# A change to a kernel

A Trainium2 kernel in raw Bass. Each change is traced through the code before it is run; then its result is given, and at the end why.

## The inputs

From the reference program:

~~~python
D_MODEL = 1024
BATCH = 1
SEQ = 512
DEPTH = 1
HEAD_DIM = 128
HEADS_PER_GROUP = 4
ATTN_GROUPS = ((128, 1), (512, 4), (2048, 16))
N_ATTN_GROUPS = len(ATTN_GROUPS)
ATTN_HEADS = HEADS_PER_GROUP * N_ATTN_GROUPS
ATTN_QK_WIDTH = ATTN_HEADS * HEAD_DIM
ATTN_OUT_WIDTH = HEADS_PER_GROUP * HEAD_DIM
BLOCK = 128
ROPE_THETA = 500000.0
ROPE_DIM = HEAD_DIM // 4
SSM_WIDTH = 512
SSM_GROUP = 16
SSM_GROUPS = SSM_WIDTH // SSM_GROUP
SSM_STATE = 64
DT_MIN = 0.001
DT_MAX = 0.1
D_FF = -(-8 * D_MODEL // (3 * 256)) * 256
PLE_DIM = 256
EPS = 1e-6
IN_WIDTH = 3 * ATTN_QK_WIDTH + SSM_WIDTH + 2 * D_MODEL
D_RNN = 1280
RNN_BLOCK = 64
N_RNN_BLOCKS = D_RNN // RNN_BLOCK
CONV_WIDTH = 4
LRU_C = 8.0
N_HEADS_MLA = 16
QK_NOPE = 64
QK_ROPE = 32
V_HEAD = 64
Q_LORA = 384
KV_LORA = 256
ROPE_THETA_2 = 10000.0
Q_BLOCK = 128
D_FF_2 = 2816
FFN_CONV = 3
D_IN = D_RNN + Q_LORA + KV_LORA + QK_ROPE + 2 * D_MODEL
_drawn_inputs = setup_inputs
def setup_inputs(seed=0):
    out = dict(first_inputs(seed))
    for name, value in second_inputs(seed + 1).items():
        if name != "x":
            out[name + "_2"] = value
    return out
def setup_inputs(seed=0):
    import zlib
    import numpy as np
    out = dict(_drawn_inputs(seed))
    spreads = {}
    factors = {'g_mix': 4.196,
     'a_re': 64.0,
     'a_im': 3.316,
     'log_dt': 3.399,
     'b_re': 4.681,
     'b_im': 4.644,
     'c_re': 4.599,
     'c_im': 4.662,
     'b_ada_2': 3.9,
     'norm1_g_2': 8.0,
     'conv_b_2': 7.179,
     'b_gate_a_2': 64.0,
     'b_gate_x_2': 59.294,
     'q_norm_g_2': 8.0,
     'w_uq_2': 2.888,
     'kv_norm_g_2': 8.0,
     'norm2_g_2': 8.0,
     'ffn_conv_b_2': 34.467,
     'final_g_2': 7.57}
    for name, (base, spread) in spreads.items():
        noise = np.random.default_rng([zlib.crc32(name.encode()), seed]).standard_normal(out[name].shape)
        drawn = base * np.exp(spread * noise) if base else spread * noise
        out[name] = __import__('jax').numpy.asarray(drawn.astype(out[name].dtype))
    for name, factor in factors.items():
        out[name] = (out[name] * factor).astype(out[name].dtype)
    return out
~~~

## The kernel

This version passes the check below. Parts that the changes do not touch are left out, as marked.

~~~python
import math
from contextlib import ExitStack
import numpy as np
import concourse.bass as bass
from concourse import mybir
F32 = mybir.dt.float32
F32R = mybir.dt.float32r
BF16 = mybir.dt.bfloat16
I32 = mybir.dt.int32
ALU = mybir.AluOpType
ACT = mybir.ActivationFunctionType
AX = mybir.AxisListType.X
ADD, SUB, MUL, MAX, MIN = ALU.add, ALU.subtract, ALU.mult, ALU.max, ALU.min
T = 512
CB = 8
W = CB * 128
NRAW, NHL = 4, 3
# ... lines 18 to 25 left out
SMALL = [("g_mix", 8), ("g_ffn", 8), ("g_final", 8), ("n1", 8), ("n2", 8), ("gf2", 8), ("b_ada", 48),
# ... lines 27 to 34 left out
NSMALL = _o
HALF, S_N1, S_N2, S_GF = 94, 32, 40, 48
ST_M, ST_D, ST_1, ST_2, ST_R1, ST_R12, ST_V2, ST_K, ST_Q, ST_N3, ST_F, ST_SP, ST_MM, ST_MD = (
    0, 48, 96, 100, 104, 108, 112, 116, 120, 124, 128, 132, 202, 218)
SHARED = {}
for _sem, _kinds in {
        "copied": "hi_a u_raw rb_sb bT ple lat grnn uv_a gmla rows_sb sel_r vn T y4 brep qn q_sb kn k_sb v_sb raw rawb raw2 rawb2 gs fin_a kr_a",
        "sigmoids": "gate gsig gb_s pg_s lru_r lru_i grnn_s gmla_s",
# ... lines 43 to 49 stand in the diff
        "roped": "ropes ropeq ropek",
        "ssm_dve": "ssm_t scan yt lam",
        "turned": "bTp vtr ptr0 ptr1 rows otr"}.items():
    for _kind in _kinds.split():
        SHARED[_kind] = _sem
class Counts:
    def __init__(self, nc, ctx):
        self.nc, self.ctx = nc, ctx
# ... lines 58 to 63 left out
    def sig(self, kind, *key, by=1):
        name = SHARED.get(kind, kind)
        n = self.total.get(name, 0) + by
        self.total[name] = n
        if (kind,) + key in self.value:
            raise ValueError(f"{kind} {key} twice")
        self.value[(kind,) + key] = n
        return self.sem(kind), by
    def at(self, kind, *key):
        if self.known is None:
            return self.sem(kind), 1
        return self.sem(kind), self.known[(kind,) + key]
    def start(self):
        self.known, self.value, self.total = self.value, {}, {}
class Dry:
# ... lines 79 to 82 left out
    tensor_tensor_scan = stream_shuffle = reciprocal = dma_start = op
X_RAW = range(51, 59)
XG, RBS = [(22, 23), (24, 25), (26, 27), (28, 29), (67, 68), (69, 70), (71, 72), (73, 74)], 66
# ... lines 86 to 99 left out
GATE = [57, 53, 77, 55, 56, 76, 59, 60, 61, 62, 58, 79, 51, 52, 75, 54]
SIG, NORMED = (43, 44), (42, 43, 44)
HS = range(34, 42)
# ... lines 103 to 113 left out
QL, KL = [(49, 50), (30, 31), (72, 73)], [(32, 33), (47, 48)]
# ... lines 115 to 121 left out
ACTS2 = [(42 + 2 * m, 43 + 2 * m) for m in range(11)]
XS = [(20, 21), (22, 23), (24, 25), (26, 27), (28, 29), (42, 43), (44, 45), (46, 47)]
XS2 = [(16, 17), (18, 19), (20, 21), (22, 23), (27, 28), (29, 30), (31, 32), (42, 43)]
OG, OT = range(0, 8), range(8, 16)
# ... lines 126 to 135 left out
def program(nc, blocks, wst, xT, pT, small, consts, pos1, pos2, cT, wadaT, bcmp, ccmp, gblk, spare, spare2, us, ys, shd, out):
    ctx = ExitStack()
    with ctx:
        def sb(name, shape, dt=F32):
            return ctx.enter_context(nc.sbuf_tensor(name, shape, dt))
        raw = sb("raw", [128, NRAW * W])
        whi = sb("whi", [128, NHL * W], F32R)
        wlo = sb("wlo", [128, NHL * W], F32R)
        sm = sb("sm", [128, NSMALL])
        ident = sb("ident", [128, 128])
        ones = sb("ones", [128, 128])
        maskb = sb("maskb", [128, 7 * 128], BF16)
        mod = sb("mod", [128, 48])
        scl = sb("scl", [128, 96])
        stat = sb("stat", [128, 240])
# ... lines 151 to 158 left out
        B = [ctx.enter_context(nc.psum_tensor(f"bank{i}", [128, 512], F32))[:, :] for i in range(8)]
        counts = Counts(nc, ctx)
        sig, at = counts.sig, counts.at
        def now(kind):
            return counts.sem(kind), counts.total[kind]
        def F(i, n=1):
            return tf[i] if n == 1 else wide[i]
        def R(i):
            return tr[i]
        def col(name, i=0, n=1):
            return sm[:, SOFF[name] + i:SOFF[name] + i + n]
# ... lines 170 to 175 stand in the diff
            return first.get((name, m), 0) // CB
        def on_pool(c):
            return first.get(("uq", 0), 10 ** 6) // CB <= c <= first.get(("pm", 2), 0) // CB or c == first.get(("up", 0), 0) // CB + 4
        def lo_at(c):
            return at("log" if on_pool(c) else "lov", c)
        M_PREV, M_DIAG, M_BLK, M_LAST, FAR = 0, 128, 256, 896, 3.0e38
        def score_parts(g, part):
            if g:
# ... lines 184 to 188 left out
        def tensor(e):
            count = [0]
            def blk(name, k, m, bank, hi, lo, start, stop):
                n = count[0]
                count[0] += 1
                c = n // CB
                if n == 0:
                    e.wait_ge(*at("lo_a"))
                elif n % CB == 0 or n == 4:
                    e.wait_ge(*lo_at(c))
                blocks[n:n + 1] = [(name, k, m[1] if type(m) is tuple else m)]
                first.setdefault((name, m), n)
                done[name, m] = n
                o = c % NHL * W + n % CB * 128
                e.matmul(bank, whi[:, o:o + 128], hi, start=start, stop=False)
                e.matmul(bank, whi[:, o:o + 128], lo, start=False, stop=False)
                e.matmul(bank, wlo[:, o:o + 128], hi, start=False, stop=stop).then_inc(*sig("blk", n))
            def proj(name, m, bank, ops, ks=None, k0=0, need=None):
                for k in range(len(ops)) if ks is None else ks:
                    if need:
                        e.wait_ge(*at("oplo", need, k))
                    hi, lo = ops[k]
                    blk(name, k0 + k, m, bank, R(hi), R(lo), k == 0, k == len(ops) - 1)
            def proj2(a, ma, ba, b, mb, bb, ops, need, k0=0):
                for k in range(len(ops)):
                    proj(a, ma, ba, ops, [k], k0, need)
                    proj(b, mb, bb, ops, [k], k0)
            def total(name, acc, bank, last=7):
                e.wait_ge(*at("acc", name, last))
                for j in range(4):
# ... lines 219 to 235 stand in the diff
            def spread(name, dg, bank):
                e.wait_ge(*at("dg", name))
                e.matmul(bank, ones[:, :], F(dg), start=True, stop=True).then_inc(*sig("rb", name))
            def turn(bank, tile, n, kind, *key):
                for c in range(n):
                    ins = e.transpose(bank[:, c * 128:(c + 1) * 128], F(tile)[:, c * 128:(c + 1) * 128], ident[:, :])
                ins.then_inc(*sig(kind, *key))
            e.wait_ge(*at("ones"))
            for _ in range(14):
                e.matmul(B[7][:, 0:128], ones[:, :], ones[:, :], start=True, stop=True)
# ... lines 246 to 258 left out
            def score(b, part):
# ... lines 260 to 266 left out
                elif b >= 3:
# ... lines 268 to 304 left out
            def ssm_b(j):
                e.wait_ge(*at("bT", j, 1))
                e.wait_ge(*at("u4", j, 3))
                for c in range(2):
                    for k in range(4):
                        ks = slice(k * 128, (k + 1) * 128)
                        ins = e.matmul(B[5 + c][:, ks], F(BT[c])[:, ks], F(U4)[:, ks], start=True, stop=True)
                ins.then_inc(*sig("bu", j))
            def ssm_c(j):
                e.wait_ge(*at("T", j, 3))
                e.wait_ge(*at("state", j))
                for k in range(4):
                    ks, o = slice(k * 128, (k + 1) * 128), 160 * k + 32
# ... lines 318 to 332 left out
            def share(h):
# ... lines 334 to 336 left out
                for g in range(3):
                    if h:
                        e.wait_ge(*at("omul", h - 1, g))
                    e.matmul(B[2 + g], R(SELR)[0:64, h * 128:(h + 1) * 128], R(SHARE[g])[0:64, :], start=True, stop=True).then_inc(*sig("bc", h, g))
# ... lines 341 to 441 left out
            def gate_rnn(i):
# ... lines 443 to 447 left out
                for c in range(2):
                    for x in range(2):
                        of, to = slice(64 * x, 64 * x + 64), slice(64 * (x ^ c), 64 * (x ^ c) + 64)
# ... lines 451 to 485 left out
            for hf in range(2):
                bs = []
                for k in range(2):
# ... lines 489 to 498 left out
                    hi, lo = KL[k]
                    for j in range(4):
                        js = slice(j * 128, (j + 1) * 128)
# ... lines 502 to 506 left out
                        e.matmul(bs[j], R(hi)[:, js], wlo[:, o:o + 512], start=False, stop=k == 1).then_inc(*sig("blk", n + j))
# ... lines 508 to 547 left out
            def mscore(h, n):
# ... lines 549 to 563 left out
                e.matmul(bk[:, 0:w], F(QM[h % 2])[K, n * 128:(n + 1) * 128], F(KM[h % 2])[K, 0:w], start=True, stop=True,
                         skip_group_check=True).then_inc(*sig("msc", h, n))
# ... lines 566 to 577 left out
            def mtimes(h, kb):
# ... lines 579 to 585 left out
                for x in (h - 1, h):
                    rows_ = slice(64 * (x % 2), 64 * (x % 2) + 64)
                    vo = x % 8 * 64
                    e.matmul(B[7][rows_, c0:512], F(VS[x // 8][kb])[:, vo:vo + 64], F(PTM[x % 2][kb])[:, c0:512],
                             start=kb == 0, stop=True, skip_group_check=True).then_inc(*sig("mpv", x, kb))
# ... lines 591 to 676 left out
            def bank2(x, *freed_by):
                e.wait_ge(*at(*freed[-4]))
                freed.append(freed_by)
                return B[x % 4]
            freed[:] = [("gmla", 7), ("mmax", 15, 1), ("mg2_ev", 0), ("mg2_ev", 1)]
            for m in range(2, 8):
                proj("pm", m, bank2(m, "mg2_ev", m), YM)
            ba, bb = bank2(0, "h_o2", 0), bank2(1, "h_o2", 1)
            proj2("out2", 0, ba, "out2", 1, bb, NN, "mg2")
            for m in range(2, 8):
                proj("out2", m, bank2(m, "h_o2", m), NN)
            ba, bb = bank2(0, "raw2", 0), bank2(1, "raw2", 1)
# ... lines 689 to 697 left out
            for hf in range(2):
                for m in range(11 * hf if hf else 1, 11 * hf + 11):
                    ba, bb = bank2(p, "cv_g", m), bank2(p + 1, "cv_u", m)
                    p += 2
                    if m == 1:
                        proj2("up", m, ba, "up", 22 + m, bb, N1, "n3")
                    else:
                        proj("up", m, ba, N1)
                        proj("up", 22 + m, bb, N1)
                ba, bb = bank2(p, "h_dn", hf, 0), bank2(p + 1, "h_dn", hf, 1)
                for k in range(11):
# ... lines 709 to 736 stand in the diff
                for c in range(ready[0], min(b // CB + 3, NCHUNK)):
                    e.wait_ge(*at("w%d" % (c % NRAW), c))
                    if c >= NHL:
                        e.wait_ge(*at("blk", CB * (c - NHL + 1) - 1))
                    e.activation(whi[:, c % NHL * W:(c % NHL + 1) * W], raw[:, c % NRAW * W:(c % NRAW + 1) * W],
                                 ACT.Copy).then_inc(*sig("hi", c))
                    ready[0] = c + 1
            def start_of(name, m):
                prep(first.get((name, m), 0))
            def square(name, k, src, acc, tmp, scale=1.0):
                if k > 2:
                    e.wait_ge(*at("acc", name, k - 2))
                e.activation(F(acc if k == 0 else tmp[k % 2]), src, ACT.Square, scale=scale).then_inc(*sig("sq", name, k))
            e.wait_ge(*at("small"))
            e.activation(F(PP)[:, 0:16], col("ldt", 0, 16), ACT.Exp).then_inc(*sig("dt"))
            e.wait_ge(*at("sp0", "w"))
            e.activation(whi[:, 0:512], raw[:, 0:512], ACT.Copy).then_inc(*sig("hi_a"))
            for k in range(9):
                if k < 8:
                    e.wait_ge(*at("io%d" % k, 0))
                    e.activation(R(XG[k][0]), F(X_RAW[k]), ACT.Copy, scale=col("g_mix", k)).then_inc(*sig("ophi", "xg", k))
                if k == 0:
                    e.wait_ge(*at("w0", 0))
                    e.activation(whi[:, 512:W], raw[:, 512:W], ACT.Copy).then_inc(*sig("hi", 0))
# ... lines 761 to 766 left out
                if k in (2, 4, 6):
                    prep(4 * k - 2 * CB)
                if k:
                    square("n1", k - 1, F(X_RAW[k - 1]), 59, (60, 61))
            prep(3 * CB)
            def halves(name, n, w, ops, k0=0):
                for k in range(k0, n):
                    e.wait_ge(*at("w", name, k))
                    e.activation(R(ops[k][0]), F(w[k % len(w)]), ACT.Copy).then_inc(*sig("ophi", name, k))
                    if name == "n1":
                        if k in (1, 3, 4, 6):
                            u_raw((0, 0, None, 1, 2, None, 3)[k])
                        elif k in (2, 5):
                            prep((k // 3 + 4) * CB)
            def u_raw(j):
                e.wait_ge(*made("in", 36 + j))
# ... lines 783 to 793 left out
            def exps(b, part):
# ... lines 795 to 797 left out
                for n, o, w in score_parts(g, part):
                    c, m = ST_D + g * 16 + n * 4 + h, ST_M + g * 16 + n * 4 + h
                    ins = e.activation(F(PR[part])[:, o:o + w], B[2 + part][:, o:o + w], ACT.Exp, scale=-1.0,
                                       bias=stat[:, m:m + 1], accum_out=stat[:, c:c + 1])
                ins.then_inc(*sig("p", b, part))
            def gate(j):
                e.wait_ge(*made("in", 40 + j))
# ... lines 805 to 811 left out
            def attn_hi(h):
                e.wait_ge(*at("at_sum", h))
                e.activation(R(AT[h][0]), F(O[0][h]), ACT.Copy).then_inc(*sig("ophi", "at", h))
# ... lines 815 to 833 left out
            for a in range(17):
# ... lines 835 to 849 left out
                if 1 <= a <= 12:
                    d = DIL[b % 3]
                    e.wait_ge(*made("in", 24 + b % 3 * 4 + b // 3))
# ... lines 853 to 857 left out
                if a == 14:
                    for g in range(3):
                        e.wait_ge(*at("rel", g))
                        e.activation(F(ROWS[0][g])[0:4, :], F(ROWS[0][g])[0:4, :], ACT.Exp, scale=-1.0).then_inc(*sig("rex", g))
                if a == 16:
                    attn_hi(2)
                if a < 12:
                    d = DIL[a % 3]
                    start_of("in", 12 + m0)
                    e.wait_ge(*made("in", m0))
# ... lines 868 to 881 left out
                if a == 14:
                    e.wait_ge(*at("selp"))
                    e.activation(R(SELR)[0:64, :], F(SELP)[0:64, :], ACT.Copy).then_inc(*sig("sel_r"))
# ... lines 885 to 888 left out
                if a < 12:
                    start_of("in", 24 + m0)
                    e.wait_ge(*made("in", 12 + m0))
# ... lines 892 to 927 left out
            for m in range(2, 8):
                start_of("ap", m)
                if m == 2:
# ... lines 931 to 934 left out
                    for y in range(4):
                        e.wait_ge(*at("gelu", y))
                        e.activation(R(Y_OP[y][0]), F(U[y]), ACT.Copy).then_inc(*sig("ophi", "y", y))
# ... lines 938 to 1033 left out
            def lru_sigmoids(i):
# ... lines 1035 to 1037 left out
                for x in range(2):
                    to, of = slice(64 * x, 64 * x + 64), slice(64 - 64 * x, 128 - 64 * x)
# ... lines 1040 to 1052 left out
            for m in range(2, 24):
# ... lines 1054 to 1064 left out
                if m >= 17:
# ... lines 1066 to 1069 left out
                    e.wait_ge(*made("in2", 16 + i))
# ... lines 1071 to 1087 left out
                if m == 19:
                    for k in range(2):
                        e.wait_ge(*at("w", "kl", k))
                        e.activation(R(KL[k][0]), F(LAT[3 + k]), ACT.Copy).then_inc(*sig("ophi", "kl", k))
                if m == 20:
                    for k in range(3):
                        e.wait_ge(*at("w", "ql", k))
                        e.activation(R(QL[k][0]), F(LAT[k]), ACT.Copy).then_inc(*sig("ophi", "ql", k))
                if m == 21:
                    e.wait_ge(*at("kr"))
                    e.activation(F(KM[0])[64:96, :], F(KR)[64:96, :], ACT.Copy, scale=SC2)
                    e.activation(F(KM[1])[0:32, :], F(KR)[0:32, :], ACT.Copy, scale=SC2).then_inc(*sig("kr_a"))
# ... lines 1100 to 1102 left out
            e.wait_ge(*made("in2", 23))
# ... lines 1104 to 1106 left out
            for hf in range(2):
                prep(first.get(("uv", hf), 0))
                for j in range(4):
                    e.wait_ge(*made("uv", (hf, j)))
# ... lines 1111 to 1119 left out
            def pair(x, to, bank, kind, scale):
# ... lines 1121 to 1123 left out
                e.activation(F(to[x % 2])[rows_, :], bank[rows_, :], ACT.Copy, scale=scale).then_inc(*sig(kind, x))
            def q_copy(h):
                e.wait_ge(*made("uq", h // 2))
                pair(h, QM, B[0], "mq", 1.0)
            def k_copy(h):
                e.wait_ge(*made("uk", h // 2))
                pair(h, KM, B[1], "km", SC2)
            def mexp(h, n):
# ... lines 1132 to 1134 left out
                e.activation(prob(h, n), prob(h, n), ACT.Exp, scale=-1.0, bias=stat[:, ST_MM + z + n:ST_MM + z + n + 1],
                             accum_out=stat[:, ST_MD + z + n:ST_MD + z + n + 1]).then_inc(*sig("mexp", h, n))
# ... lines 1137 to 1146 left out
            def fill(n):
                f0 = fills[0]
                fills[0] += n
                for m in range(8):
                    if f0 < 8 * m + 8 <= f0 + n:
                        e.wait_ge(*made("in2", 24 + m))
                        e.activation(F(GMLA[m]), B[2], ACT.Copy).then_inc(*sig("gmla", m))
            def ym_hi(j):
                e.wait_ge(*at("mpv", 2 * j + 1, 3))
                e.activation(R(YM[j][0]), B[7], ACT.Copy).then_inc(*sig("ophi", "ym", j))
# ... lines 1157 to 1199 left out
            for m in range(8):
# ... lines 1201 to 1204 left out
                if m:
                    e.wait_ge(*at("mg2", m - 1))
                    e.activation(R(NN[m - 1][0]), F(GMLA[m - 1]), ACT.Copy).then_inc(*sig("ophi", "mg2", m - 1))
            prep(first.get(("out2", 0), 0))
            e.wait_ge(*at("mg2", 7))
            e.activation(R(NN[7][0]), F(GMLA[7]), ACT.Copy).then_inc(*sig("ophi", "mg2", 7))
            prep(first.get(("out2", 0), 0) + 8)
            for m in range(8):
                if m >= 2:
                    start_of("out2", m)
                e.wait_ge(*at("h_o2", m))
                square("n3", m, F(HS[m]), 24, (25, 26))
                e.activation(R(XS2[m][0]), F(HS[m]), ACT.Copy, scale=scl[:, S_N2 + m:S_N2 + m + 1]).then_inc(*sig("ophi", "xs2", m))
            prep(first.get(("up", 0), 0) + 16)
            for k in range(8):
                e.wait_ge(*at("w", "n3", k))
                e.activation(R(N1[k][0]), F(CU[k % 3]), ACT.Identity, bias=mod[:, 24 + k:25 + k]).then_inc(*sig("ophi", "n3", k))
                if k == 7:
                    prep(first.get(("up", 0), 0) + 24)
            for i in range(2):
                e.wait_ge(*made("up", 22 * i))
                e.activation(F(70 + i), B[i], ACT.Copy).then_inc(*sig("raw2", i))
            prep(first.get(("up", 0), 0) + 24)
            for i in range(2):
                e.wait_ge(*at("rawn2", i))
                e.activation(F(70 + i), F(70 + i), ACT.Identity, bias=stat[:, 237 + i:238 + i]).then_inc(*sig("rawb2", i))
            p = 0
            for hf in range(2):
                for m in range(11 * hf, 11 * hf + 11):
                    if m:
                        prep(first.get(("up", m), 0) + (8 if m < 4 else 0))
                    if m % 11:
                        e.wait_ge(*at("ua", m - 1))
                        e.activation(R(ACTS2[(m - 1) % 11][0]), F(CG[(m - 1) % 3]), ACT.Copy).then_inc(*sig("ophi", "ua", m - 1))
                    if m:
                        e.wait_ge(*made("up", m))
# ... lines 1241 to 1244 left out
                    e.activation(F(CG[m % 3]), B[p % 4] if m else F(70), ACT.Identity, bias=col("fcb", m), scale=col("fcw", 88 + m)).then_inc(
# ... lines 1246 to 1250 left out
                    if m:
                        e.wait_ge(*made("up", 22 + m))
                    else:
                        e.wait_ge(*at("rawb2", 1))
                    e.activation(F(CU[m % 3]), B[(p + 1) % 4] if m else F(71), ACT.Identity, bias=col("fcb", 22 + m),
                                 scale=col("fcw", 110 + m)).then_inc(*sig("cv1", m))
                    p += 2
                m = 11 * hf + 10
                prep(first.get(("dn", (hf, 0)), 0))
                e.wait_ge(*at("ua", m))
                e.activation(R(ACTS2[10][0]), F(CG[m % 3]), ACT.Copy).then_inc(*sig("ophi", "ua", m))
                prep(first.get(("dn", (hf, 0)), 0) + 16)
                p += 8
                for m in range(8):
                    if m >= 2:
                        start_of("dn", (hf, m))
# ... lines 1267 to 1282 stand in the diff
                for c in range(ready[0], min(b // CB + 3, NCHUNK)):
                    ready[0] = c + 1
                    if not on_pool(c):
                        h = c % NHL * W
                        e.wait_ge(*at("hi", c))
                        e.tensor_tensor(wlo[:, h:h + W], raw[:, c % NRAW * W:(c % NRAW + 1) * W], whi[:, h:h + W].bitcast(F32),
                                        SUB).then_inc(*sig("lov", c))
            def start_of(name, m):
# ... lines 1291 to 1294 left out
            def add_up(name, k, acc, tmp):
                e.wait_ge(*at("sq", name, k))
                if k > 1:
                    e.wait_ge(*at("acc", name, k - 1))
                e.tensor_tensor(F(acc), F(acc), F(tmp[k % 2]), ADD).then_inc(*sig("acc", name, k))
            def variance(name, bank, width, so):
                e.wait_ge(*at("tot", name))
                e.tensor_scalar(stat[:, so:so + 4], bank[:, 0:4], 1.0 / width, 1e-6, MUL, ADD).then_inc(*sig("var", name))
            def diagonal(name, so, tile):
                e.wait_ge(*at("rstd", name))
                e.tensor_tensor(F(tile).rearrange("p (j c) -> p j c", j=4), ident[:, :].unsqueeze(1).to_broadcast([128, 4, 128]),
                                stat[:, so:so + 4].unsqueeze(2).to_broadcast([128, 4, 128]), MUL).then_inc(*sig("dg", name))
            def low(name, k, src, hi, lo):
                e.wait_ge(*at("ophi", name, k))
                e.tensor_tensor(R(lo), src, R(hi).bitcast(F32), SUB).then_inc(*sig("oplo", name, k))
            def scaled(name, n, src, g, rb, w, ops, ahead=()):
                e.wait_ge(*at("rb", name))
                for k in range(n + 1):
# ... lines 1313 to 1319 left out
                    if k in ahead:
                        prep((ahead.index(k) + 4) * CB)
            def modulated(name, rb, w, ops, so, sh, ahead):
                for k in range(9):
# ... lines 1324 to 1328 left out
                    if k:
                        hi, lo = ops[k - 1]
                        e.wait_ge(*at("ophi", name, k - 1))
                        e.scalar_tensor_tensor(out=R(lo), in0=F(w[(k - 1) % 3]), scalar=mod[:, sh + k - 1:sh + k],
                                               in1=R(hi).bitcast(F32), op0=ADD, op1=SUB).then_inc(*sig("oplo", name, k - 1))
                prep(ahead)
            def sincos(kind, src, tmp):
# ... lines 1336 to 1343 left out
                e.tensor_scalar(tmp, tmp, PI_IN, -PI_IN, MIN, MAX).then_inc(*sig(kind, 1))
            e.memset(ones[:, :], 1.0).then_inc(*sig("ones"))
            e.memset(scl[:, HALF + 1:HALF + 2], 1e-6)
            e.memset(scl[:, HALF:HALF + 1], -0.5).then_inc(*sig("half"))
            pv = [F(PP)[:, 16 * i:16 * i + 16] for i in range(32)]
            dt, x_, e_, ang, tmp, sn, cs, mag, bre, bim, nr, den, zre, zim, u1, u2, _, _, nxt_r, nxt_i, mag4 = pv[:21]
# ... lines 1350 to 1352 left out
            e.tensor_tensor(wlo[:, 0:512], raw[:, 0:512], whi[:, 0:512].bitcast(F32), SUB).then_inc(*sig("lo_a"))
            for k in range(8):
                hi, lo = XG[k]
# ... lines 1356 to 1358 left out
                if k == 0:
                    e.wait_ge(*at("hi", 0))
                    e.tensor_tensor(wlo[:, 512:W], raw[:, 512:W], whi[:, 512:W].bitcast(F32), SUB).then_inc(*sig("lov", 0))
# ... lines 1362 to 1383 left out
            e.wait_ge(*at("ident"))
# ... lines 1385 to 1598 left out
            for m in range(8):
# ... lines 1600 to 1603 left out
                s, gs = F(SIG[m % 2]), F(GATE[8 + m])
# ... lines 1605 to 1619 left out
                e.tensor_tensor(F(HS[m]), F(HS[m]), B[m % 4], ADD).then_inc(*sig("h_out", m))
# ... lines 1621 to 1659 left out
            def ada(m):
# ... lines 1661 to 1666 left out
                to = F(PART)[:, m:m + 1] if m < 48 else stat[:, 187 + m:188 + m]
# ... lines 1668 to 1708 left out
                    e.tensor_tensor(F(HS[m]), F(HS[m]), B[(p + m) % 4], ADD).then_inc(*sig("h_fd", hf, m))
# ... lines 1710 to 1725 left out
            def raw_lo(name, k, ops, so):
                hi, lo = ops[k]
# ... lines 1728 to 1740 left out
                e.tensor_tensor(F(HS[m]), F(HS[m]), s, ADD).then_inc(*sig("h_pg", m))
# ... lines 1742 to 1745 left out
            e.scalar_tensor_tensor(out=F(52), in0=F(72), scalar=1e-6, in1=F(52), op0=MUL, op1=ADD).then_inc(*sig("acc", "r12", 8))
# ... lines 1747 to 1773 left out
            def x2(k):
# ... lines 1775 to 1868 left out
            def pr_out(m):
# ... lines 1870 to 1872 left out
                e.wait_ge(*made("pr", m))
# ... lines 1874 to 1877 left out
            def rope4(g):
                bank = B[0 if g else 2]
                e.wait_ge(*made("ur", g))
# ... lines 1881 to 1886 left out
            def mrope(h):
                to = slice(64, 96) if h % 2 == 0 else slice(0, 32)
# ... lines 1889 to 1892 left out
                e.tensor_tensor(F(QM[h % 2])[to, :], F(RM[0])[of, :], F(RM[1])[of, :], ADD).then_inc(*sig("mrope", h))
            def mmax(h, n):
# ... lines 1895 to 1905 left out
                e.tensor_tensor_reduce(prob(h, n), bk[:, 0:w], maskb[:, M_LAST - w:M_LAST], -1.0, FAR, ADD, MIN,
                                       stat[:, c:c + 1]).then_inc(*sig("mmax", h, n))
            def mnorm(h, n):
# ... lines 1909 to 1911 left out
                e.tensor_scalar(prob(h, n), prob(h, n), stat[:, c:c + 1], None, MUL).then_inc(*sig("mnorm", h, n))
# ... lines 1913 to 1956 left out
            for m in range(8):
# ... lines 1958 to 1961 left out
                e.wait_ge(*made("pm", m))
# ... lines 1963 to 1971 left out
            for m in range(8):
# ... lines 1973 to 1979 left out
                e.wait_ge(*made("out2", m))
                e.scalar_tensor_tensor(out=F(HS[m]), in0=B[m % 4], scalar=mod[:, 16 + m:17 + m], in1=F(HS[m]), op0=MUL,
                                       op1=ADD).then_inc(*sig("h_o2", m))
# ... lines 1983 to 1994 left out
            def conv2(t, bk, mt):
                then(e.scalar_tensor_tensor(out=F(t)[:, 1:512], in0=bk[:, 0:511], scalar=col("fcw", 44 + mt), in1=F(t)[:, 1:512],
                                            op0=MUL, op1=ADD))
                return e.scalar_tensor_tensor(out=F(t)[:, 2:512], in0=bk[:, 0:510], scalar=col("fcw", mt), in1=F(t)[:, 2:512],
                                              op0=MUL, op1=ADD)
            p = 0
            for hf in range(2):
                for m in range(11 * hf, 11 * hf + 11):
                    if m:
                        prep(first.get(("up", m), 0) + (8 if m < 4 else 0))
                    if m % 11:
                        low("ua", m - 1, F(CG[(m - 1) % 3]), *ACTS2[(m - 1) % 11])
# ... lines 2007 to 2014 left out
                    e.tensor_tensor(F(CG[m % 3]), F(CG[m % 3]), F(CU[m % 3]), MUL).then_inc(*sig("ua", m))
                    p += 2
                m = 11 * hf + 10
                prep(first.get(("dn", (hf, 0)), 0))
                low("ua", m, F(CG[m % 3]), *ACTS2[10])
                prep(first.get(("dn", (hf, 0)), 0) + 16)
                for m in range(8):
                    if m >= 2:
# ... lines 2023 to 2038 stand in the diff
                for c in range(ready[0], min(b // CB + 3, NCHUNK)):
                    ready[0] = c + 1
                    if on_pool(c):
                        h = c % NHL * W
                        e.wait_ge(*at("hi", c))
                        e.tensor_tensor(wlo[:, h:h + W], raw[:, c % NRAW * W:(c % NRAW + 1) * W], whi[:, h:h + W].bitcast(F32),
                                        SUB).then_inc(*sig("log", c))
            def start_of(name, m):
                prep(first.get((name, m), 0))
            def root(name, so):
                e.wait_ge(*at("var", name))
                st = stat[:, so:so + 4]
                e.tensor_tensor(st, st, scl[:, HALF:HALF + 1].to_broadcast([128, 4]), ALU.pow).then_inc(*sig("rstd", name))
# ... lines 2052 to 2063 left out
            def square():
                e.tensor_tensor(u1, cur_r, cur_r, MUL)
                e.tensor_tensor(u2, cur_i, cur_i, MUL)
                then(e.tensor_tensor(nxt, cur_r, cur_i, MUL))
                e.tensor_tensor(cur_r, u1, u2, SUB)
                then(e.tensor_tensor(cur_i, nxt, nxt, ADD))
# ... lines 2070 to 2163 left out
            def rotation(j):
# ... lines 2165 to 2184 left out
                e.memset(scl[:, 17:18], 0.0).then_inc(*sig("rot", j))
# ... lines 2186 to 2197 left out
            e.memset(R(SHARE[2])[0:64, :].bitcast(F32), 0.0).then_inc(*sig("share0"))
# ... lines 2199 to 2222 left out
        def sync(e):
            ready = [0]
            def chunks(n):
                for c in range(ready[0], min(n, NCHUNK)):
                    ready[0] = c + 1
                    if c >= NRAW:
                        e.wait_ge(*lo_at(c - NRAW))
                    e.dma_start(raw[:, c % NRAW * W:(c % NRAW + 1) * W], wst[c]).then_inc(*sig("w%d" % (c % NRAW), c, by=16))
# ... lines 2231 to 2234 left out
            for k in range(8):
                e.dma_start(F(X_RAW[k]), xT[k]).then_inc(*sig("io%d" % k, 0, by=16))
                if k == 0:
                    e.dma_start(raw[:, 512:W], wst[0][:, 512:W]).then_inc(*sig("w0", 0, by=16))
# ... lines 2239 to 2241 left out
            e.dma_start(ident[:, :], consts[:, 0:128]).then_inc(*sig("ident", by=16))
# ... lines 2243 to 2248 left out
            def load_shift(x, so):
                e.wait_ge(*at("mod") if x == 0 else at("ada", 49))
                e.dma_start(shd[x], mod[:, so:so + 8]).then_inc(*sig("shd", x, by=16))
# ... lines 2252 to 2287 left out
            for k in range(8):
                e.dma_start(F(HS[k]), xT[k]).then_inc(*sig("h%d" % k, 0, by=16))
            until("pp", 0)
            e.wait_ge(*made("ga", 7))
# ... lines 2292 to 2295 left out
            for m in range(51):
                if m >= 3:
# ... lines 2298 to 2300 left out
                    elif u < 26:
                        until("fd", (0, max(u - 18, 0)))
                    elif u < 45:
# ... lines 2304 to 2316 left out
            e.wait_ge(*made("fd", (1, 7)))
            for i in range(5):
                e.dma_start(F(GW[i]), gblk[i]).then_inc(*sig("gw", i, by=16))
            for k in range(8):
                until("in2", 3 + k)
                e.wait_ge(*at("x2", k))
                e.dma_start(spare[k], F(HS[k])).then_inc(*sig("h%d" % k, 1, by=16))
# ... lines 2324 to 2329 left out
            e.wait_ge(*made("in2", 31))
            for m in range(5):
                e.wait_ge(*at("sp%d" % m, 0))
                e.dma_start(F(GR2[m]), spare2[m]).then_inc(*sig("sp%d" % m, 1, by=16))
            e.wait_ge(*at("msc", 15, 0))
            for m in range(5, 8):
                e.wait_ge(*at("sp%d" % m, 0))
                e.dma_start(F(GR2[m]), spare2[m]).then_inc(*sig("sp%d" % m, 1, by=16))
            e.wait_ge(*at("mpv", 15, 3))
            for k in range(8):
# ... lines 2340 to 2346 stand in the diff
                    e.wait_ge(*at("fin_a", k - 4))
                e.dma_start(out[k % 4][:, k // 4 * 512:k // 4 * 512 + 512], F(OT[k])).then_inc(*sig("io%d" % k, 1, by=16))
            for k in range(8):
                e.wait_ge(*at("io%d" % k, 1))
        dry = Dry()
        for engine in (tensor, scalar, vector, gpsimd, sync):
            engine(dry)
        counts.start()
# ... lines 2355 to 2373 left out
def lay_out(x):
# ... lines 2375 to 2378 left out
    parts = dict(
        g_mix=columns(x["g_mix"], 8), g_ffn=columns(x["g_ffn"], 8), g_final=columns(x["g_final"], 8),
        n1=columns(x["norm1_g_2"], 8), n2=columns(x["norm2_g_2"], 8), gf2=columns(x["final_g_2"], 8),
# ... lines 2382 to 2441 left out
def kernel(**inputs):
# ... lines 2443 to 2455 left out
    blocks = []
    program(nc, blocks, wst, spare=spare, spare2=spare2, us=us, ys=ys, shd=shd, out=out, **args)
# ... lines 2458 to 2461 left out
~~~

## The check

Each version is built for the chip and then run in the instruction-level simulator with its race detector on. The run must end, and the outputs must be finite and agree with the reference within bounds. A version can fail by a data race, a semaphore race, a deadlock, NaN or inf, wrong values, a read of memory that it has not written, or a refusal by the build. The simulator fills memory that was never written with NaN and refuses most reads of bytes that still belong to an earlier tile.

## Change 1, to the kernel above

~~~diff
--- before.py
+++ after.py
@@ -43,7 +43,7 @@
         "tables": "dt sin cos lru_z cr gelu rex",
         "lru_act": "lru_t lru_e lru_q root",
         "angles": "lo_a ang ang1 ang2 rel wts lru_a mod pow bpad masks",
-        "residual": "h_out h_fd h_pg h_o2 h_dn x2 inv fin",
+        "residual": "h_out h_fd h_pg h_o2 h_dn x2 inv fin hd7 gs7",
         "gated": "ap ga_ev mg fu_ev pr_ev mg2_ev mg2 ua",
         "lru_dve": "rawn rawn2 lru_m lru_b mrot lru_xv lru_h conv krsh kr kr_set",
         "ssm_pool": "u rot bz bl cp state pow share0", "lru_pool": "lru_ix",
@@ -170,6 +170,8 @@
         def half(ap, c):
             return ap[:, 256 * c:256 * c + 256].rearrange("p (i c) -> p i c", i=16)
         first, done = {}, {}
+        def out_bank(half_, j):
+            return B[(7 if half_ else 3) if j == 3 else j if half_ else 4 + j]
         def made(name, m):
             return at("blk", done[name, m])
         def chunk_at(name, m):
@@ -219,17 +221,16 @@
                     ins = e.matmul(bank[:, j:j + 1], F(acc)[:, j * 128:(j + 1) * 128], ones[:, 0:1], start=True, stop=True,
                                    skip_group_check=True)
                 ins.then_inc(*sig("tot", name))
-            def total2(name, acc, bank):
-                e.wait_ge(*at("acc", name, 6))
-                for j in range(4):
-                    e.matmul(bank[:, j:j + 1], F(acc)[:, j * 128:(j + 1) * 128], ones[:, 0:1], start=j == 0, stop=False,
-                             skip_group_check=True)
-            def total3(name, tmp, bank):
-                e.wait_ge(*at("sq", name, 7))
-                for j in range(4):
-                    ins = e.matmul(bank[:, j:j + 1], F(tmp)[:, j * 128:(j + 1) * 128], ones[:, 0:1], start=False, stop=True,
-                                   skip_group_check=True)
-                ins.then_inc(*sig("tot", name))
+            def half_total(t, bank):
+                e.wait_ge(*at("acc", "fin", 6))
+                for x in range(2):
+                    e.matmul(bank[:, x:x + 1], F(64)[:, 256 * t + 128 * x:256 * t + 128 * x + 128], ones[:, 0:1], start=x == 0,
+                             stop=False, skip_group_check=True)
+                e.wait_ge(*at("sq", "fin", 7, t))
+                for x in range(2):
+                    ins = e.matmul(bank[:, x:x + 1], F(66)[:, 256 * t + 128 * x:256 * t + 128 * x + 128], ones[:, 0:1],
+                                   start=False, stop=True, skip_group_check=True)
+                ins.then_inc(*sig("tot", "fin", t))
             def busy(bank, n):
                 for _ in range(n):
                     e.matmul(bank[:, 128:256], ones[:, :], ones[:, :], start=True, stop=True)
@@ -709,28 +710,67 @@
                     e.wait_ge(*at("oplo", "ua", 11 * hf + k))
                     proj("dn", (hf, 0), ba, ACTS2, [k], 11 * hf)
                     proj("dn", (hf, 1), bb, ACTS2, [k], 11 * hf)
-                for m in range(2, 8):
+                for m in range(2, 8 - hf):
                     proj("dn", (hf, m), bank2(p + m, "h_dn", hf, m), ACTS2, k0=11 * hf)
                 p += 8
-            def out_turn(half_, js, ms):
-                for j in js:
-                    if half_ and ms[0] == 4:
+            n0, last_bank = count[0], bank2(p - 1, "hd7", 1)
+            count[0] += 11
+            def last(t, ks):
+                to = (B[7] if t else last_bank)[:, 256 * t:256 * t + 256]
+                for k in ks:
+                    n = n0 + k
+                    if t == 0:
+                        if n % CB == 0:
+                            e.wait_ge(*lo_at(n // CB))
+                        blocks[n:n + 1] = [("dn", 11 + k, 7)]
+                        first.setdefault(("dn", (1, 7)), n)
+                    o = n // CB % NHL * W + n % CB * 128
+                    hi, lo = (R(x)[:, 256 * t:256 * t + 256] for x in ACTS2[k])
+                    e.matmul(to, whi[:, o:o + 128], hi, start=k == 0, stop=False, skip_group_check=True)
+                    e.matmul(to, whi[:, o:o + 128], lo, start=False, stop=False, skip_group_check=True)
+                    ins = e.matmul(to, wlo[:, o:o + 128], hi, start=False, stop=k == 10, skip_group_check=True)
+                    if k == 10:
+                        ins.then_inc(*sig("dn7", t))
+            def out_turn(half_, j, ms):
+                if half_ and ms[0] == 4:
+                    if j < 3:
                         e.wait_ge(*at("h_dn", 1, 4 + j))
-                        if j == 0:
-                            e.wait_ge(*at("root", "fin"))
-                    for m in ms:
+                    else:
+                        e.wait_ge(*at("hd7", 1))
+                elif j == 3:
+                    e.wait_ge(*at("hd7", 0))
+                for m in ms:
+                    if m < 7:
                         e.wait_ge(*at("gs", m))
-                        ins = e.transpose(B[(0 if half_ else 4) + j][:, m % 4 * 128:m % 4 * 128 + 128],
-                                          F(OG[m])[:, j * 128:(j + 1) * 128], ident[:, :])
-                    if ms[-1] % 4 == 3:
-                        ins.then_inc(*sig("otr", half_, j))
-            sums_at = B[0][:, 508:512]
-            e.wait_ge(*at("h_dn", 1, 4))
-            total2("fin", 64, sums_at)
-            out_turn(0, range(4), [0, 1])
-            total3("fin", 66, sums_at)
-            out_turn(0, range(4), [2, 3])
-            out_turn(1, range(4), [4, 5, 6, 7])
+                    else:
+                        e.wait_ge(*at("gs7", j // 2))
+                    ins = e.transpose(out_bank(half_, j)[:, m % 4 * 128:m % 4 * 128 + 128],
+                                      F(OG[m])[:, j * 128:(j + 1) * 128], ident[:, :])
+                if ms[-1] % 4 == 3:
+                    ins.then_inc(*sig("otr", half_, j))
+            last(0, range(11))
+            last(1, [0, 1])
+            out_turn(0, 0, [0, 1, 2, 3])
+            out_turn(0, 1, [0, 1, 2, 3])
+            last(1, [2, 3])
+            out_turn(1, 0, [4, 5, 6])
+            out_turn(1, 1, [4, 5, 6])
+            last(1, [4])
+            half_total(0, B[6])
+            last(1, [5, 6])
+            out_turn(1, 0, [7])
+            out_turn(1, 1, [7])
+            out_turn(0, 3, [0, 1, 2, 3])
+            last(1, [7, 8])
+            e.wait_ge(*at("root", "fin", 0))
+            out_turn(0, 2, [0, 1, 2, 3])
+            last(1, [9, 10])
+            out_turn(1, 2, [4, 5, 6])
+            e.wait_ge(*at("fin", 0))
+            half_total(1, B[4])
+            out_turn(1, 3, [4, 5, 6])
+            out_turn(1, 2, [7])
+            out_turn(1, 3, [7])
         def scalar(e):
             ready = [0]
             def prep(b):
@@ -1267,16 +1307,23 @@
                     if hf:
                         if m == 0:
                             e.activation(stat[:, 234:235], scl[:, HALF + 1:HALF + 2], ACT.Sqrt)
-                        e.wait_ge(*at("h_dn", 1, m))
-                        square("fin", m, F(HS[m]), 64, (65, 66))
-                        e.activation(F(OG[m]), F(HS[m]), ACT.Copy, scale=col("gf2", m)).then_inc(*sig("gs", m))
-            st = stat[:, ST_F:ST_F + 4]
-            e.wait_ge(*at("tot", "fin"))
-            e.activation(st, B[0][:, 508:512], ACT.Sqrt, scale=1.0 / 1024, bias=scl[:, HALF + 1:HALF + 2]).then_inc(*sig("root", "fin"))
-            e.wait_ge(*at("inv", "fin"))
-            for j in range(4):
-                e.wait_ge(*at("otr", 1, j))
-                e.activation(F(OT[4 + j]), B[j], ACT.Copy, scale=stat[:, ST_F + j:ST_F + j + 1]).then_inc(*sig("fin_a", j))
+                        if m < 7:
+                            e.wait_ge(*at("h_dn", 1, m))
+                            square("fin", m, F(HS[m]), 64, (65, 66))
+                            e.activation(F(OG[m]), F(HS[m]), ACT.Copy, scale=col("gf2", m)).then_inc(*sig("gs", m))
+            e.wait_ge(*at("acc", "fin", 5))
+            for t in range(2):
+                cols = slice(256 * t, 256 * t + 256)
+                e.wait_ge(*at("hd7", t))
+                e.activation(F(66)[:, cols], F(HS[7])[:, cols], ACT.Square).then_inc(*sig("sq", "fin", 7, t))
+                e.wait_ge(*at("tot", "fin", t))
+                e.activation(stat[:, ST_F + 2 * t:ST_F + 2 * t + 2], B[4 if t else 6][:, 0:2], ACT.Sqrt, scale=1.0 / 1024,
+                             bias=scl[:, HALF + 1:HALF + 2]).then_inc(*sig("root", "fin", t))
+                e.wait_ge(*at("inv", "fin", t))
+                for j in (2 * t, 2 * t + 1):
+                    e.wait_ge(*at("otr", 1, j))
+                    e.activation(F(OT[4 + j]), out_bank(1, j), ACT.Copy, scale=stat[:, ST_F + j:ST_F + j + 1]).then_inc(
+                        *sig("fin_a", j))
         def vector(e):
             ready = [0]
             def prep(b):
@@ -2023,16 +2070,25 @@
                         start_of("dn", (hf, m))
                     if hf and m >= 2:
                         add_up("fin", m - 1, 64, (65, 66))
-                    e.wait_ge(*made("dn", (hf, m)))
-                    e.scalar_tensor_tensor(out=F(HS[m]), in0=B[(p + m) % 4], scalar=mod[:, 40 + m:41 + m], in1=F(HS[m]), op0=MUL,
-                                           op1=ADD).then_inc(*sig("h_dn", hf, m))
+                    if not hf or m < 7:
+                        e.wait_ge(*made("dn", (hf, m)))
+                        e.scalar_tensor_tensor(out=F(HS[m]), in0=B[(p + m) % 4], scalar=mod[:, 40 + m:41 + m], in1=F(HS[m]),
+                                               op0=MUL, op1=ADD).then_inc(*sig("h_dn", hf, m))
                 p += 8
-            e.wait_ge(*at("root", "fin"))
-            e.reciprocal(stat[:, ST_F:ST_F + 4], stat[:, ST_F:ST_F + 4]).then_inc(*sig("inv", "fin"))
-            e.wait_ge(*at("inv", "fin"))
-            for j in range(4):
-                e.wait_ge(*at("otr", 0, j))
-                e.tensor_scalar(F(OT[j]), B[4 + j], stat[:, ST_F + j:ST_F + j + 1], None, MUL).then_inc(*sig("fin", j))
+            for t in range(2):
+                cols = slice(256 * t, 256 * t + 256)
+                e.wait_ge(*at("dn7", t))
+                e.scalar_tensor_tensor(out=F(HS[7])[:, cols], in0=(B[7] if t else B[(p - 1) % 4])[:, cols], scalar=mod[:, 47:48],
+                                       in1=F(HS[7])[:, cols], op0=MUL, op1=ADD).then_inc(*sig("hd7", t))
+                e.wait_ge(*at("hd7", t))
+                e.tensor_scalar(F(OG[7])[:, cols], F(HS[7])[:, cols], col("gf2", 7), None, MUL).then_inc(*sig("gs7", t))
+                root_at = stat[:, ST_F + 2 * t:ST_F + 2 * t + 2]
+                e.wait_ge(*at("root", "fin", t))
+                e.reciprocal(root_at, root_at).then_inc(*sig("inv", "fin", t))
+                e.wait_ge(*at("inv", "fin", t))
+                for j in (2 * t, 2 * t + 1):
+                    e.wait_ge(*at("otr", 0, j))
+                    e.tensor_scalar(F(OT[j]), out_bank(0, j), stat[:, ST_F + j:ST_F + j + 1], None, MUL).then_inc(*sig("fin", j))
         def gpsimd(e):
             ready = [0]
             def prep(b):
@@ -2340,7 +2396,7 @@
                 e.wait_ge(*at("h%d" % k, 1))
                 e.dma_start(F(HS[k]), spare[k]).then_inc(*sig("h%d" % k, 2, by=16))
             chunks(NCHUNK)
-            for k in (0, 1, 4, 2, 5, 3, 6, 7):
+            for k in (0, 4, 1, 5, 2, 6, 3, 7):
                 if k < 4:
                     e.wait_ge(*at("fin", k))
                 else:
~~~

### Trace

1. The diff, hunk by hunk.
- `SHARED`: `hd7` and `gs7` join semaphore "residual".
- `out_bank`: half 0 maps j=0..3 to B4, B5, B6, B3; half 1 maps to B0, B1, B2, B7.
- `total2`/`total3` become `half_total(t, bank)`: F(64), F(66), columns 0:2 of a bank, waits on `acc`/`sq`, signal `tot fin t`.
- Tensor tail: the `dn` loop stops at m=6 for hf=1; `last(t, ks)` does m=7 in two column halves, in `last_bank` and B7, with new semaphore `dn7`; transposes are re-ordered.
- Scalar: m=7 square by halves into F(66), root by halves, `fin_a` from `out_bank(1, j)`.
- Vector: m=7 residual, OG[7], reciprocal and `fin` by halves.
- Sync: output order 0,4,1,5,2,6,3,7.

2. Which bank is `last_bank`? The vector counter p runs 22 (hf=0 gates), +8, +22 = 52 at the second `dn`, so m sits in bank m%4. After `p += 8`, p=60 and `B[(p - 1) % 4]` is B3. The tensor engine's printed increments give the same if its left-out start is 2 past m=0, as its `bank2(p, "cv_g", m)` from m=1 needs. `freed[-4]` at that call is `h_dn 1 3`, after the entries for m=4,5,6; m=3 is the earlier occupant of B3. Allocation agrees with its reader.

3. Weight numbering. `n0 = count[0]`, then `count[0] += 11`; `last(0, range(11))` writes `blocks[n]` for n0..n0+10 with ("dn", 11+k, 7), which matches what `blk` would record for k0=11 and m=(1,7). `first` gets n0 at k=0, so `start_of("dn", (1, 7))` still works on scalar and vector. `done` gets no entry; the printed vector code skips `made` for hf=1, m=7. Other users in left-out lines cannot be checked.

4. These eleven blocks never raise `blk`. Does a chunk wait need them? Scalar waits `at("blk", CB * (c - NHL + 1) - 1)`. With N=n0+11 blocks and c at most ceil(N/8)-1, the largest index is 8*(ceil(N/8)-2)-1-8+8, bounded for NHL=3.
Corrected: c-NHL+1 is at most ceil(N/8)-3, so the index is at most 8*ceil(N/8)-25, at most N-18 = n0-7. Always before n0, so still signalled by `blk`.

5. `last(1)` re-reads the same weights later. Are they still in whi/wlo? Eleven blocks from offset r=n0%8 span at most ceil(18/8)=3 chunks, equal to NHL=3, and no chunk follows the last. Nothing overwrites them. `lo_at` is waited only in t=0 where n%8==0; a first partial chunk was waited on earlier by `blk`, and t=1 follows on the same queue. Prep at m=7 reaches n0//8+3 chunks, which covers all. Vector does that prep before its `dn7` wait and scalar before its `acc fin 5` wait, so the lo waits are fed.

6. PSUM accumulation. `last(0)` is B3 columns 0:256, `last(1)` B7 columns 256:512; each starts once at k=0 and then accumulates. The Trainium skill's PSUM page says a first matmul clears has_written over the whole bank and quadrants. Between the pieces of `last(1)` the printed writes go to B4, B5, B0, B1, B6, B0 and B1 again, B3, B6 again; none touch B7. In `half_total`, x=0 clears the bank, x=1 overwrites with a clear bit, and the second pass adds. No other write lands in B6 or B4 between the passes. Values: column x is block 2t+x, matching `stat` ST_F+2t+x. The sums hold.

7. Reuse of banks, one at a time.
- B4: `out_turn(0, 0)`, vector reads it for `fin 0`; tensor waits `fin 0` before `half_total(1, B[4])`; scalar reads after `tot fin 1`. Nothing later writes B4.
- B5: one turn, one vector read.
- B6: `half_total(0)`, scalar reads, `e.wait_ge(*at("root", "fin", 0))` precedes `out_turn(0, 2)`.
- B3: `last(0)`, vector reads to make `hd7 0`, and `out_turn(0, 3)` takes the `elif j == 3` wait.
- B7: `last(1)`, vector reads to `hd7 1`; `out_turn(1, 3, [4, 5, 6])` waits that.
- B0, B1, B2: waits `h_dn 1 4`, 5, 6, the last readers of those banks by step 2.
Is B7 free when `last(1, [0, 1])` begins? It is ordered behind `h_dn 1 3` and the whole FFN; its last printed earlier reader is `ym_hi`, whose results fed matmuls on this queue. No collision on printed lines.

8. SBUF. F(66) is also the temporary for k=5 (`tmp[k % 2]`, tmp=(65, 66)); scalar waits `acc fin 5` before overwriting it, so vector's add has read it. k=6 uses 65, and `half_total` waits `acc fin 6`. HS[7]: vector writes columns of t, scalar reads after `hd7 t`; the other half's write is disjoint. OG[7]: vector writes after `hd7`, tensor reads block j after `gs7 j//2`, and blocks 0,1 lie in half 0, 2,3 in half 1. The m=7 test in `out_turn` is `m < 7`, so no missing `gs 7` is asked for. Tile 7's former users precede `dn7` through the tensor queue as far as shown. Same-engine reads (HS[7] after `hd7`, `stat` after `inv`) have explicit waits, which the VectorE page requires.

9. Deadlock, walked in order.
Tensor: `last(0)` gives `dn7 0`; `last(1)` pieces and turns need `gs 0..6` and `h_dn 1 4/5`, all from before the tail. Then `half_total(0)` needs `acc fin 6` (vector m=7: `add_up` of k=6) and `sq fin 7 0`.
Vector: `dn7 0`, `hd7 0`, `gs7 0`, then waits `root fin 0`.
Scalar: `hd7 0`, `sq fin 7 0`, waits `tot fin 0`, root 0. No circle.
Vector then inverts and needs `otr 0 0`, `otr 0 1`, both issued before `half_total(0)`. Scalar needs `otr 1 0`, `otr 1 1`, issued with [7] right after, on `gs7 0`. Tensor goes on through `root fin 0` to `dn7 1`, then `fin 0`, already available. `half_total(1)` needs `sq fin 7 1`; scalar reaches it after `fin_a 1`, vector reaches `hd7 1` after `fin 1`. The last turns need `gs7 1`, which vector makes before waiting `root fin 1`. Everything drains.

10. Semaphores. `otr` is signalled only when `ms[-1] % 4 == 3`: lists ending in 3 or 7, once per (half, j), eight keys. `hd7`, `gs7`, `inv`, `fin` are all raised by vector in one order; `dn7` and `tot` here by tensor; `sq`, `root`, `fin_a` here by scalar. Keys such as ("sq","fin",7,0) do not repeat ("sq","fin",7), which scalar no longer emits. One more semaphore against the 256 on the core, of which some are reserved; the total in use is left out.

11. Legality. Vector's residual has one PSUM input; `tensor_scalar` takes a [128,1] column. F32R slices of 256 columns stay in one bank. The DMA order changes only waits; each `OT[k]` still waits for `fin k` or `fin_a k-4`, and all eight keys exist.

12. Weighing. No fault follows from the printed lines. The riskiest new access is the reuse of B4 for the second sums while half-0 output still passes through it; `e.wait_ge(*at("fin", 0))` before `half_total(1, B[4])` closes it. What is left is unseen references to `made("dn", (1, 7))` or the removed helpers. The forecast is a pass.

Verdict before the run: it passes the check (chance of passing: 88 in 100).

### Result

The version passed the check. It also gave the right result on a Trainium2 chip.

## Why change 1 passed

A near version failed with a data race:

~~~text
PsumBankConflict: PSUM bank conflict (core 0): DVE READ(bank3) and the earlier PE WRITE(bank3) both use PSUM bank 3, partitions 0-31, and nothing orders them: the earlier instruction is PE instruction #7620 and engine DVE is only synchronized with PE instructions through #7601.
Prior Instruction I-8865 :  PE Matmult out=[dt.float32@bank3_set+256:[[512, 128], [1, 256]]] in=[dt.float32r@tiler49_set+256:[[512, 128], [1, 256]], dt.float32r@whi_set+1536:[[3072, 128], [1, 128]]] start_tensor_calc=False stop_tensor_calc=False tile_size=(128, 128) tile_position=(0, 0) 
[cut]
~~~

From that version to this one (the hunks that bear on the fault; 3 others are left out):

~~~diff
--- before.py
+++ after.py
@@ -171,4 +171,6 @@
             return ap[:, 256 * c:256 * c + 256].rearrange("p (i c) -> p i c", i=16)
         first, done = {}, {}
+        def out_bank(half_, j):
+            return B[(7 if half_ else 3) if j == 3 else j if half_ else 4 + j]
         def made(name, m):
             return at("blk", done[name, m])
@@ -715,5 +717,5 @@
             count[0] += 11
             def last(t, ks):
-                to = last_bank[:, 256 * t:256 * t + 256]
+                to = (B[7] if t else last_bank)[:, 256 * t:256 * t + 256]
                 for k in ks:
                     n = n0 + k
@@ -736,4 +738,6 @@
                     else:
                         e.wait_ge(*at("hd7", 1))
+                elif j == 3:
+                    e.wait_ge(*at("hd7", 0))
                 for m in ms:
                     if m < 7:
@@ -2074,5 +2079,5 @@
                 cols = slice(256 * t, 256 * t + 256)
                 e.wait_ge(*at("dn7", t))
-                e.scalar_tensor_tensor(out=F(HS[7])[:, cols], in0=B[(p - 1) % 4][:, cols], scalar=mod[:, 47:48],
+                e.scalar_tensor_tensor(out=F(HS[7])[:, cols], in0=(B[7] if t else B[(p - 1) % 4])[:, cols], scalar=mod[:, 47:48],
                                        in1=F(HS[7])[:, cols], op0=MUL, op1=ADD).then_inc(*sig("hd7", t))
                 e.wait_ge(*at("hd7", t))
~~~

The easiest place to break was the last `dn` block, done in two column halves: vector reads half 0 while the tensor queue still writes half 1. `to = (B[7] if t else last_bank)[:, 256 * t:256 * t + 256]` keeps them apart, with half 0 in B3 and half 1 in B7; vector's `in0=(B[7] if t else B[(p - 1) % 4])[:, cols]` follows.

The near version had `to = last_bank[...]` for both halves. Its message names a PE write at `bank3_set+256` from `tiler49_set+256`. Tile 49 is the low part of `ACTS2[3]`, so the write belongs to `last(1, [2, 3])`. The DVE read of bank 3, synchronized only through PE instruction #7601, is likely the half-0 residual after `dn7 0`; PE #7620 lies beyond that. Disjoint columns do not help. The message conflicts by bank and partitions, and the PSUM page of the Trainium skill says two engines in one bank and quadrant collide even at disjoint columns.

B3 is then used again by `out_turn(0, 3, ...)`, where `elif j == 3` waits for `hd7 0`, after vector's read. B7 gets its transposes only after `hd7 1`.

The trace in hindsight. The forecast was right. Steps 6 and 7 decided it: `last(0)` in B3, `last(1)` in B7, and a `hd7` wait before each bank is reused. Step 4 opens with "8*(ceil(N/8)-2)-1-8+8"; the value is 8*ceil(N/8)-25, at most n0-7, which the step itself then gives. The recounts of p=52 and 60, B3, `h_dn 1 3`, at most three weight chunks and eight `otr` keys agree. Step 12 ranked B4 first, while the near run broke at B3. Step 2 leaned on the left-out start of p in the tensor code, step 7 on unseen users of B7, and steps 3, 10 and 12 left doubts on unseen references and the semaphore total; the pass settles these.

To carry over. When a matmul output is split into column halves so that another engine can read the first while TensorE writes the second, check that the halves are in different PSUM banks, and that each bank's next write waits for its reader.
